# A change to a kernel

A Trainium2 kernel in Tile for eight cores. Each change is traced through the code before it is run; then its result is given, and at the end why.

## The inputs

From the reference program:

~~~python
D_MODEL = 2048
BATCH = 1
SEQ = 256
DEPTH = 2
CHUNK = 64
N_MIXERS = 2
HEAD_DIM = 64
N_HEADS = D_MODEL // HEAD_DIM
D_DECAY_LORA = max(32, int(round(1.8 * D_MODEL ** 0.5 / 32)) * 32)
D_AAA_LORA = max(32, int(round(1.8 * D_MODEL ** 0.5 / 32)) * 32)
D_GATE_LORA = max(32, int(round(0.6 * D_MODEL ** 0.8 / 32)) * 32)
D_FF = -(-8 * D_MODEL // (3 * 256)) * 256
Q_BLOCK = 128
RMS_EPS = 1e-6
GN_EPS = 64e-5
kernel_name = "rwkv7_fox_interleaved_hybrid"
_drawn_inputs = setup_float32
def setup_float32(seed: int = 0) -> dict:
    key = jax.random.key(0)
    ks = iter(jax.random.split(key, 40))
    D, H, N = D_MODEL, N_HEADS, HEAD_DIM
    nA = (DEPTH + N_MIXERS - 1) // N_MIXERS
    nB = DEPTH // N_MIXERS
    f32 = jnp.float32
    def nrm(shape, fan_in, scale=1.0):
        return scale * fan_in ** -0.5 * jax.random.normal(next(ks), shape, f32)
    def gain(shape):
        return 1.0 + 0.02 * jax.random.normal(next(ks), shape, f32)
    def unif(shape, lo, hi):
        return jax.random.uniform(next(ks), shape, f32, lo, hi)
    def small(shape, scale):
        return scale * jax.random.normal(next(ks), shape, f32)
    return {
        "x": jax.random.normal(next(ks), (BATCH, SEQ, D), f32),
        "a_norm_g": gain((nA, D)),
        "a_mix": unif((nA, 6, D), 0.0, 1.0),
        "a_w_rkv": nrm((nA, 3, D, D), D),
        "a_w0": unif((nA, D), -6.5, -1.5),
        "a_w1": nrm((nA, D, D_DECAY_LORA), D),
        "a_w2": nrm((nA, D_DECAY_LORA, D), D_DECAY_LORA, 0.5),
        "a_a0": small((nA, D), 0.1),
        "a_a1": nrm((nA, D, D_AAA_LORA), D),
        "a_a2": nrm((nA, D_AAA_LORA, D), D_AAA_LORA, 0.5),
        "a_g1": nrm((nA, D, D_GATE_LORA), D),
        "a_g2": nrm((nA, D_GATE_LORA, D), D_GATE_LORA),
        "a_k_k": 0.85 + small((nA, D), 0.05),
        "a_k_a": 1.0 + small((nA, D), 0.05),
        "a_r_k": small((nA, H, N), 0.1),
        "a_lnx_g": gain((nA, D)),
        "a_lnx_b": small((nA, D), 0.02),
        "a_w_o": nrm((nA, D, D), D),
        "b_norm_g": gain((nB, D)),
        "b_w_in": nrm((nB, D, 4 * D + 3 * H), D),
        "b_b_f": unif((nB, H), 1.0, 5.0),
        "b_qn_g": gain((nB, N)),
        "b_kn_g": gain((nB, N)),
        "b_on_g": gain((nB, D)),
        "b_w_o": nrm((nB, D, D), D),
        "f_norm_g": gain((DEPTH, D)),
        "f_w_gu": nrm((DEPTH, D, 2 * D_FF), D),
        "f_w_d": nrm((DEPTH, D_FF, D), D_FF),
        "final_g": gain((D,)),
    }
def setup_float32(seed=0):
    import zlib
    import numpy as np
    out = dict(_drawn_inputs(seed))
    spreads = {}
    factors = {'a_w1': 4.608,
     'a_w2': 4.52,
     'a_lnx_g': 4.463,
     'a_lnx_b': 2.922,
     'b_norm_g': 4.427,
     'b_qn_g': 8.0,
     'b_kn_g': 8.0,
     'b_on_g': 6.878,
     'f_norm_g': 2.859,
     'final_g': 2.737}
    for name, (base, spread) in spreads.items():
        noise = np.random.default_rng([zlib.crc32(name.encode()), seed]).standard_normal(out[name].shape)
        drawn = base * np.exp(spread * noise) if base else spread * noise
        out[name] = __import__('jax').numpy.asarray(drawn.astype(out[name].dtype))
    for name, factor in factors.items():
        out[name] = (out[name] * factor).astype(out[name].dtype)
    return out
def setup_inputs():
    return {k: jnp.asarray(v).astype(jnp.bfloat16) for k, v in setup_float32(0).items()}
~~~

## The kernel

This version passes the check below. Parts that the changes do not touch are left out, as marked.

~~~python
import math
import numpy as np
import ml_dtypes
import concourse.bass as bass
from concourse import mybir
F32 = mybir.dt.float32
F32R = mybir.dt.float32r
F16 = mybir.dt.float16
BF16 = mybir.dt.bfloat16
A = mybir.AluOpType
AF = mybir.ActivationFunctionType
AX = mybir.AxisListType
KAPPA = 0.5 * math.exp(-0.5)
EIGHT = ("core_a", "core_b", "hbm")
def input_shard_spec():
    e = EIGHT
    col = (None, e)
    return {
        "a_w_rkv": (None, None, None, e),
# ... lines 20 to 70 left out
(I_TRI, I_SH, I_E, I_BO, I_ST, I_IN, I_P16T, I_O16, I_O32, I_P16, I_NEG, I_ONE) = range(12)
def kernel(tc, ins, outs):
    nc = tc.nc
    V, S, P, T = nc.vector, nc.scalar, nc.gpsimd, nc.tensor
    out = outs[0]
    x = ins["x"]
# ... lines 77 to 83 left out
    import contextlib
    es = contextlib.ExitStack()
    cst = es.enter_context(tc.sbuf_pool(name="cst", bufs=1))
    wring = es.enter_context(tc.sbuf_pool(name="wring", bufs=12))
    ex = es.enter_context(tc.sbuf_pool(name="ex", bufs=1))
    wk = es.enter_context(tc.sbuf_pool(name="wk", bufs=2))
    psA = es.enter_context(tc.psum_pool(name="psA", bufs=4))
    psS = [es.enter_context(tc.psum_pool(name=f"psS{i}", bufs=2)) for i in range(2)]
    def pacc(shape, dt=F32):
        return psA.tile(shape, dt, name="acc")
    def psm(hf, shape, dt=F32):
        return psS[hf].tile(shape, dt, name=f"sm{hf}")
    es_x = contextlib.ExitStack()
    mixp = es_x.enter_context(tc.sbuf_pool(name="mixp", bufs=1))
    es_in = contextlib.ExitStack()
    xin = es_in.enter_context(tc.sbuf_pool(name="xin", bufs=1))
    D = nc.sync.dma_start
    xt = [xin.tile([128, 2048], BF16, name=f"xt{hf}") for hf in range(2)]
    gB = xin.tile([128, 2048], BF16, name="gB")
    cea = cst.tile([128, 3, 128], BF16, name="cea")
    mix96 = xin.tile([96, 128], BF16, name="mix96")
    lw = xin.tile([128, 16, 56], BF16, name="lw")
# ... lines 106 to 117 stand in the diff
    P.dma_start(out=w2a[0:96, 0:256], in_=ins["a_w2"][0])
    P.dma_start(out=w2a[0:96, 256:512], in_=ins["a_a2"][0])
    P.dma_start(out=w2a[96:97, 0:256], in_=ins["a_w0"][0:1, :])
    P.dma_start(out=w2a[96:97, 256:512], in_=ins["a_a0"][0:1, :])
    for i, ap in enumerate([ins["a_k_k"][0, :], ins["a_k_a"][0, :]]):
        P.dma_start(out=prm[:, i, :], in_=ap.partition_broadcast(128))
# ... lines 124 to 129 stand in the diff
            d = nc.sync.dma_start(out=dst, in_=src)
            if len(w_dmas) >= W:
# ... lines 132 to 137 stand in the diff
        view = src2d.rearrange("(k p) c -> p k c", p=128)[:, 8 * kh:8 * kh + 8, c0 if isinstance(c0, slice) else bass.ds(c0, n)]
        t_ = wload(lambda t_: [(t_[:, 0:8 * n].rearrange("p (k c) -> p k c", k=8), view)], W=W)
        return t_[:, 0:8 * n].rearrange("p (k c) -> p k c", k=8)
    cpk = cst.tile([128, 12, 128], BF16, name="cpk")
# ... lines 142 to 159 left out
    V.memset(mhalf[:], -0.5)
    V.memset(S0bd[:].bitcast(F32), 0.0)
    for hf in range(2):
# ... lines 163 to 168 stand in the diff
    def consts2():
        mv = mixT[:].rearrange("p (a k) -> p a k", a=6)
        for a0, c0, n in ((3, 0, 12), (4, 12, 12), (5, 24, 32)):
            P.tensor_tensor(lws[:, :, c0:c0 + n], lw[:, :, c0:c0 + n], mv[:, a0, :].unsqueeze(2).broadcast_to([128, 16, n]), A.mult)
    def consts3():
        P.tensor_copy(cr[:, 0:2, :], cea[:, 1:3, :])
        P.tensor_copy(cf[:, 2, :], cea[:, 0, :])
    def consts4():
        P.tensor_copy(cr[:, 2:4, :], cpk[:, I_SH:I_E + 1, :])
        P.tensor_copy(cf[:, 0, :], cpk[:, I_TRI, :])
        P.tensor_copy(cf[:, 1, :], cpk[:, I_BO, :])
        P.tensor_copy(cf[:, 3, :], cpk[:, I_ONE, :])
        P.tensor_copy(indr[:], ccol[:, 4:8])
        P.tensor_scalar(kah[:], prm[:, 1, :], 0.5, 0.0, A.mult, A.add)
    def params2():
        D(out=cpk[:].rearrange("p a b -> p (a b)"), in_=c_packed[:, :])
        D(out=g2[:], in_=ins["a_g2"][0].rearrange("(k p) c -> p k c", p=128))
    def params2b():
        for i, ap in enumerate([ins["a_r_k"][0].rearrange("h n -> (h n)"), ins["a_lnx_g"][0, :], ins["a_lnx_b"][0, :]]):
            D(out=prm[:, 2 + i, :], in_=ap.partition_broadcast(128))
        for hf in range(2):
            D(out=xres[hf][:], in_=x[0, bass.ds(pid * 16 + 128 * hf, 16), :].rearrange("t (g c) -> (t g) c", g=8))
        for i, ap in enumerate([ins["f_norm_g"][0, :], ins["b_norm_g"][0, :], ins["f_norm_g"][1, :], ins["final_g"][:]]):
            src = ap.rearrange("(g c) -> g c", g=8)
            D(out=gw[:, i, :], in_=bass.AP(tensor=src.tensor, offset=src.offset, ap=[[0, 16], [256, 8], [1, 256]]))
    def params3():
        D(out=selb[:], in_=c_sel[:, :])
        D(out=fxp[:, 0, :], in_=ins["b_qn_g"][0, :].partition_broadcast(128))
        D(out=fxp[:, 1, :], in_=ins["b_kn_g"][0, :].partition_broadcast(128))
        D(out=onb[:], in_=ins["b_on_g"][0, :].partition_broadcast(128))
        D(out=bfb[:], in_=ins["b_b_f"][0, :].partition_broadcast(128))
# ... lines 200 to 208 left out
    def rsqrt(dst, src, n):
        P.tensor_tensor(dst, src, mhalf[:, 0:n], A.pow)
# ... lines 211 to 216 left out
    hT = mixp.tile([128, 16, 258], F16, name="hT")
    xx = mixp.tile([128, 16, 256], F16, name="xx")
    stat = [dict(), dict()]
    def hview(hf, k):
        return hT[:, k, 2 + 128 * hf:130 + 128 * hf]
    def norm_sq(hf):
        junk = xin.tile([128, 2048], F16, name="junk")
        ss2 = xin.tile([128, 2], F32, name=f"ssx{hf}")
        for q in range(2):
            sl = slice(1024 * q, 1024 * q + 1024)
            S.activation(junk[:, sl], xt[hf][:, sl], AF.Square, accum_out=ss2[:, q:q + 1])
# ... lines 228 to 234 stand in the diff
        ss = wk.tile([128, 1], F32, name="ss")
        V.tensor_tensor(ss[:], ss2[:, 0:1], ss2[:, 1:2], A.add)
        V.tensor_scalar(ss[:], ss[:], 1.0 / 2048, 1e-6, A.mult, A.add)
        rs = wk.tile([128, 1], F32, name="rs")
        rsqrt(rs[:], ss[:], 1)
        dg = xin.tile([128, 128], F16, name=f"dg{hf}")
        V.tensor_scalar(dg[:], idh[:], rs[:], None, A.mult)
        stat[hf]["dg"] = dg
    def norm_T(hf):
        xg, dg = stat[hf]["xg"], stat[hf]["dg"]
        t0 = 2 + 128 * hf
        for q in range(4):
# ... lines 247 to 253 stand in the diff
            sl = slice(8 * q, 8 * q + 8)
            V.tensor_tensor(xx[:, sl, t0:t0 + 128], hT[:, sl, t0 + 1:t0 + 129], hT[:, sl, t0 + 2:t0 + 130], A.subtract)
    xm = [None] * 3
    def mix_tiles():
        for j in (1, 2, 0):
            xm[j] = [wring.tile([128, 2048], F16, name="w")[:].rearrange("p (k t) -> p k t", k=8) for _ in range(2)]
    def xmv(j, hf, k):
        return xm[j][k // 8][:, k % 8, 128 * hf:128 * hf + 128]
    def mix_add(j, hf):
        t0 = 128 * hf
        for q in range(2):
            v_ = xm[j][q][:, :, t0:t0 + 128]
            V.tensor_tensor(v_, v_, hT[:, 8 * q:8 * q + 8, t0 + 2:t0 + 130], A.add)
    def mix_k(hf):
        for k in range(16):
            V.tensor_scalar(xmv(1, hf, k), xx[:, k, 128 * hf:128 * hf + 128], mixT[:, 16 + k:17 + k], None, A.mult)
    def mix_v(k0, k1):
        for k in range(k0, k1):
            S.activation(xm[2][k // 8][:, k % 8, :], xx[:, k, :], AF.Copy, scale=mixT[:, 32 + k:33 + k])
    def mix_r(k0, k1):
# ... lines 274 to 279 stand in the diff
            T.matmul(lp[hf][:, 0:56], hview(hf, k), lw[:, k, :], start=(k == 0), stop=False)
    def lora_x(hf):
        for k in range(16):
            T.matmul(lp[hf][:, 0:56], xx[:, k, 128 * hf:128 * hf + 128], lws[:, k, :], start=False, stop=(k == 15))
    def lora_send(hf):
        cc = cc_holder["cc"]
        p = lp[hf]
        ls = wk.tile([128, 56], F16, name="ls")
        th = wk.tile([128, 32], F32, name="lth")
# ... lines 289 to 295 stand in the diff
    st = [dict(), dict()]
    acc3 = [None] * 3
    def proj(j, hf, wr, split=False):
        if acc3[j] is None:
            acc3[j] = pacc([128, 512])
        dst = acc3[j][:, 256 * hf:256 * hf + 256]
        st[hf]["rkv"[j]] = dst
# ... lines 303 to 310 stand in the diff
        d = st[hf]
        p = psm(hf, [128, 4, 256], F16)
        lc = wk.tile([128, 2, 8, 12], F16, name="lc")
        lg = wk.tile([128, 8, 32], F16, name="lgc")
        V.tensor_copy(lc[:], lab[hf][:, :, 0:24].rearrange("p r (j c) -> p j r c", j=2))
        P.tensor_copy(lg[:], lab[hf][:, :, 24:56])
        for q in range(2):
# ... lines 318 to 329 stand in the diff
        T.matmul(c[:, 0:256], cr[:, 0, :], th[:, 0:256], start=True, stop=True)
        T.matmul(c[:, 256:512], cr[:, 1, :], th[:, 0:256], start=True, stop=True)
        S.copy(lt[:, 2:4, :], p[:, 2:4, 0:128])
        e1 = sc.tile([128, 256], F32, name="e1")
        e2 = sc.tile([128, 256], F32, name="e2")
        e3 = sc.tile([128, 256], F32, name=f"e3{hf}")
        S.activation(e2[:], c[:, 0:256], AF.Exp, bias=ccol[:, 1:2], scale=KAPPA)
# ... lines 337 to 342 stand in the diff
        def sct(shape, dt, nm):
            return sc.tile(shape, dt, name=f"{nm}{hf}")
        e1, e2, e3 = d["e"]
        kp = d["k"]
        tha = f(d["th"][:, 256:512])
# ... lines 348 to 352 left out
        V.scalar_tensor_tensor(m[:], tha, -1.0, kah[:], A.add, A.mult)
        ss = wk.tile([128, 4], F32, name="ss4")
        V.tensor_reduce(ss[:], h4(sq[:]), AX.X, A.add)
# ... lines 356 to 359 left out
        V.scalar_tensor_tensor(k2[:], m[:], 1.0, kp, A.add, A.mult)
# ... lines 361 to 363 left out
        at = sp.tile([128, 256], F32, name="at")
        V.scalar_tensor_tensor(at[:], kk[:], -1.0, e1[:], A.mult, A.mult)
        V.scalar_tensor_tensor(kk[:], tha, 1.0, kk[:], A.add, A.mult)
# ... lines 367 to 372 stand in the diff
            sl = slice(128 * q, 128 * q + 128)
            T.transpose(p1[:, q, 1, :], f(kt[:, sl]), cf[:, 2, :])
        for q in range(2):
            sl = slice(128 * q, 128 * q + 128)
            T.transpose(p2[:, q, :], at[:, sl], cf[:, 2, :])
        for q in range(2):
            sl = slice(128 * q, 128 * q + 128)
            T.transpose(p1[:, q, 0, :], f(bt[:, sl]), cf[:, 2, :])
        ar = sct([128, 2, 2, 128], F32R, "ar")
        bk = sct([128, 2, 2, 128], F32R, "bk")
        d["ar"], d["bk"] = ar, bk
# ... lines 384 to 389 stand in the diff
        At, Ta, Tb, Tm, W = mt("At"), mt("Ta"), mt("Tb"), mt("Tm"), mt("W")
        Ak, Rb, Rk = mt("Ak"), mt("Rb"), mt("Rk")
        d["At"], d["Ak"], d["Rb"], d["Rk"] = At, Ak, Rb, Rk
        G = [slice(0, 2), slice(2, 4)]
        def evac(dst, src, e):
            (V.tensor_copy if e else S.copy)(dst, src)
        def outer(l, lc_, r_, rc):
            ps = [psm(hf, [128, 2, 128]) for _ in range(2)]
# ... lines 398 to 402 left out
        d["outer"], d["G"] = outer, G
        def grp(p_, e, lhs, rhs, extra=None):
            for i in (2 * e, 2 * e + 1):
                T.matmul(p_[:, i, :], lhs[:, i, :], rhs[:, i, :], start=True, stop=extra is None)
# ... lines 407 to 412 stand in the diff
        ps = outer(bk, 0, ar, 0)
        for e in range(2):
            V.tensor_tensor(Xt[:, G[e], :], ps[e][:], mask(I_P16T, 2), A.mult)
        for e in range(2):
            V.tensor_tensor(At[:, G[e], :], ps[e][:], mask(I_ST, 2), A.mult)
# ... lines 418 to 478 stand in the diff
        return 2 * (h % 2) + h // 2
    def scan_rv(hf, sc):
        d = st[hf]
        sp = sc
        def sct(shape, dt, nm):
            return sc.tile(shape, dt, name=f"{nm}{hf}")
        ar, bk, outer, G = d["ar"], d["bk"], d["outer"], d["G"]
        rp = d["r"]
        e3 = d["e"][2]
        ps = outer(bk, 1, ar, 0)
        for e in range(2):
            V.tensor_tensor(d["Ak"][:, G[e], :], ps[e][:], mask(I_ST, 2), A.mult)
        v16 = sct([128, 256], F16, "v16")
        S.copy(v16[:], d["v"])
        d["v16"] = v16
        if hf == 0:
            v32 = sct([128, 256], F32R, "v32")
            P.tensor_copy(v32[:], v16[:])
            d["v32"] = v32
        yield
        rkw = sp.tile([128, 256], F32, name="sq")
        P.tensor_tensor(rkw[:], d["k2"][:], prm[:, 2, :], A.mult)
        rt = sp.tile([128, 256], F32, name="m")
        V.tensor_tensor(rt[:], rp, e3[:], A.mult)
        V.tensor_tensor(rkw[:], rp, rkw[:], A.mult)
        bon = wk.tile([128, 4], F32, name=f"bon{hf}")
        V.tensor_reduce(bon[:], h4(rkw[:]), AX.X, A.add)
        p1 = psm(hf, [128, 2, 128])
        for q in range(2):
            T.transpose(p1[:, q, :], rt[:, 128 * q:128 * q + 128], cf[:, 2, :])
        S.copy(ar[:, :, 1, :], p1[:])
        bv = sct([128, 256], F32, "bv")
        P.tensor_tensor(h4(bv[:]), h4(v16[:]), bc(bon[:], 64), A.mult)
        P.tensor_tensor(bv[:], bv[:], prm[:, 4, :], A.add)
        d["bv"] = bv
        yield
        for dst, c in (("Rb", 0), ("Rk", 1)):
            ps = outer(bk, c, ar, 1)
            for e in range(2):
                V.tensor_tensor(d[dst][:, G[e], :], ps[e][:], mask(I_IN, 2), A.mult)
        yield
    def scan_out(hf, sc, y_hold):
        d = st[hf]
        def sct(shape, dt, nm):
            return sc.tile(shape, dt, name=f"{nm}{hf}")
        ar, v16, T5, At = d["ar"], d["v16"], d["T5"], d["At"]
        if hf == 1:
            state_in()
            yield
        pr = psm(hf, [128, 256])
        for h in range(4):
            sl = slice(64 * h, 64 * h + 64)
            if hf == 1:
                o = 64 * (h % 2)
                T.matmul(pr[:, sl], ar[:, h // 2, 0, :], S0bd[:, h // 2, o:o + 64], start=True, stop=False)
            T.matmul(pr[:, sl], d["Ak"][:, hx(h), :], v16[:, sl], start=(hf == 0), stop=True)
        R = sct([128, 256], F16, "R")
        S.copy(R[:], pr[:])
        yield
        pz = psm(hf, [128, 256])
        for h in range(4):
            sl = slice(64 * h, 64 * h + 64)
            T.matmul(pz[:, sl], T5[:, hx(h), :], R[:, sl], start=True, stop=True)
        U = sct([128, 256], F16, "U")
        S.copy(U[:], pz[:])
        yield
        pw = psm(hf, [128, 256])
        for h in range(4):
            sl = slice(64 * h, 64 * h + 64)
            T.matmul(pw[64:128, sl], At[0:64, hx(h), 64:128], U[0:64, sl], start=True, stop=True)
        Wz = sct([128, 256], F16, "Wz")
        S.copy(Wz[64:128, :], pw[64:128, :])
        yield
        pu = psm(hf, [128, 256])
        for h in range(4):
            sl = slice(64 * h, 64 * h + 64)
            T.matmul(pu[64:128, sl], T5[64:128, hx(h), 64:128], Wz[64:128, sl], start=True, stop=True)
        V.tensor_tensor(U[64:128, :], pu[64:128, :], U[64:128, :], A.add)
        yield
        py_ = psm(hf, [128, 256])
        for h in range(4):
            sl = slice(64 * h, 64 * h + 64)
            if hf == 1:
                o = 64 * (h % 2)
                T.matmul(py_[:, sl], ar[:, h // 2, 1, :], S0bd[:, h // 2, o:o + 64], start=True, stop=False)
            T.matmul(py_[:, sl], d["Rk"][:, hx(h), :], v16[:, sl], start=(hf == 0), stop=False)
            T.matmul(py_[:, sl], d["Rb"][:, hx(h), :], U[:, sl], start=False, stop=True)
        yt = sct([128, 256], F32, "k2")
        S.copy(yt[:], py_[:])
        if hf == 0:
            U32 = sct([128, 256], F32R, "U32")
            P.tensor_copy(U32[:], U[:])
            pst = psm(hf, [128, 2, 128])
            for q in range(2):
                sl = slice(128 * q, 128 * q + 128)
                T.matmul(pst[:, q, :], d["kt"][:, sl], d["v32"][:, sl], start=True, stop=False)
                T.matmul(pst[:, q, :], d["bt"][:, sl], U32[:, sl], start=False, stop=True)
            sraw = sc.tile([128, 2, 128], F32, name="sraw")
            S.copy(sraw[:], pst[:])
            d["sraw"] = sraw
        yield
        lt = lorT[hf]
        pg = psm(hf, [128, 256])
# ... lines 582 to 590 left out
        V.tensor_scalar(vs[:], mvr[:, :, 1:2].rearrange("p a b -> p (a b)"), 64e-5, None, A.add)
# ... lines 592 to 596 left out
        V.tensor_tensor(yt[:], yt[:], d["bv"][:], A.add)
# ... lines 598 to 600 left out
        yield
    def state_in():
        pf = psm(1, [128, 2, 2])
        for q in range(2):
            sl = slice(128 * q, 128 * q + 128)
            T.matmul(pf[:, q, :], st[0]["th"][:, sl], indr[:, 0:2], start=True, stop=False)
            T.matmul(pf[:, q, :], st[1]["th"][:, sl], indr[:, 2:4], start=False, stop=True)
# ... lines 608 to 613 left out
    def out_proj(hf, yh, wo):
        p = psm(hf, [128, 8, 128], F16)
        for q in range(2):
            T.transpose(p[:, q, :], yh[:, 128 * q:128 * q + 128], idh[:])
# ... lines 618 to 631 stand in the diff
        cc.remote_dma_broadcast_einops(rsb[hf][:], par[hf][:], remote_sem=s_,
                                       rearrange="R (S t) (g c) -> S (t g) R c", sizes={"c": 256})
        cc.wait_inc(s_, 16, acquire=[rsb[hf][:]])
    def combine(hf, gi, on_pe):
        r = rsb[hf]
        xn = wk.tile([128, 256], F32, name=f"xn{hf}")
        if on_pe:
            ps1 = psm(hf, [128, 512])
            for R in range(8):
                T.matmul(ps1[:, 0:256], idh[:], r[:, R, :], start=(R == 0), stop=(R == 7))
            V.tensor_tensor(xn[:], ps1[:, 0:256], xres[hf][:], A.add)
        else:
            s1 = wk.tile([128, 4, 256], F32, name="s1", bufs=1)
            V.tensor_tensor(s1[:], r[:, 0:4, :], r[:, 4:8, :], A.add)
            V.tensor_tensor(s1[:, 0:2, :], s1[:, 0:2, :], s1[:, 2:4, :], A.add)
            V.tensor_tensor(s1[:, 0, :], s1[:, 0, :], s1[:, 1, :], A.add)
            V.tensor_tensor(xn[:], s1[:, 0, :], xres[hf][:], A.add)
# ... lines 649 to 652 left out
        xg = wk.tile([128, 256], F32, name="xgc")
        P.tensor_tensor(xg[:], xn[:], gw[:, gi, :], A.mult)
        yield
        p = psm(hf, [128, 512])
        T.matmul(p[:, 0:1], cf[:, 1, :], ss[:], start=True, stop=True)
        s2 = wk.tile([128, 1], F32, name="ss2")
        V.tensor_scalar(s2[:], p[:, 0:1], 1.0 / 2048, 1e-6, A.mult, A.add)
        rs = wk.tile([128, 1], F32, name="rs")
        rsqrt(rs[:], s2[:], 1)
        yield xg, rs
    def xchg(hf, gi, on_pe=False):
        cc = cc_holder["cc"]
        for v_ in combine(hf, gi, on_pe):
            if v_ is None:
                yield
        xg, rs = v_
        hh = wk.tile([128, 256], F16, name="hh")
        V.tensor_scalar(hh[:], xg[:], rs[:], None, A.mult)
        yield
        p = psm(hf, [128, 8, 128], F16)
        for q in range(2):
            T.transpose(p[:, q, :], hh[:, 128 * q:128 * q + 128], idh[:])
        sd = wk.tile([128, 256], F16, name="sd")
        V.tensor_copy(sd[:].rearrange("p (q g t) -> p q t g", q=2, g=8), p[:, 0:2, :].rearrange("p q (t g) -> p q t g", g=8))
        s_ = nsem()
        cc.remote_dma_broadcast_einops(agb[hf][0][:], sd[:], remote_sem=s_, repeat="R p f -> S p R f")
        cc.wait_inc(s_, 16, acquire=[agb[hf][0][:]])
        yield
# ... lines 681 to 684 left out
    def ffn(hf, wg, wu, acts):
        for b in range(3):
            p = pacc([128, 2, 2, 128])
            M = 128
            for j in range(2):
# ... lines 690 to 692 left out
                for gu, w in ((0, wg), (1, wu)):
                    for k in range(16):
                        T.matmul(p[0:m, j, gu, :], w[c][k // 8][:, k % 8, o:o + m], hk(hf, k), start=(k == 0), stop=(k == 15))
                    yield
            a = wk.tile([128, 2, 128], F16, name=f"act{b}")
            t_ = wk.tile([128, 2, 128], F32, name="tht")
            groups = [(128, slice(0, 2))] if b < 2 else [(128, slice(0, 1)), (64, slice(1, 2))]
            for m, sl in groups:
                S.activation(t_[0:m, sl, :], p[0:m, sl, 0, :], AF.Tanh, scale=0.5)
                V.scalar_tensor_tensor(t_[0:m, sl, :], t_[0:m, sl, :], 1.0, p[0:m, sl, 0, :], A.add, A.mult)
                V.tensor_tensor(a[0:m, sl, :], t_[0:m, sl, :], p[0:m, sl, 1, :], A.mult)
            acts.append(a)
    def ffn_down(hf, acts, wd):
        for n in range(4):
            a = pacc([128, 512])
# ... lines 708 to 715 left out
    def fox_proj(hf, wi, wsm, fx):
        d = st[hf]
        pf = psm(hf, [128, 512])
# ... lines 719 to 721 left out
        S.copy(hc[:, 1, :, :].rearrange("p g (r t) -> p g r t", r=8), src[:, 1])
# ... lines 723 to 726 left out
        V.tensor_tensor(xf[:], pf[:, 0:4], bfb[:], A.add)
        al = wk.tile([128, 8], F32, name=f"al{hf}")
        S.activation(al[:], pf[:, 4:12], AF.Tanh, scale=0.5)
        V.tensor_scalar(al[:], al[:], 0.5, 0.5, A.mult, A.add)
# ... lines 731 to 735 left out
        ls = fx.tile([128, 4], F32, name=f"lsg{hf}")
        V.scalar_tensor_tensor(ls[:], xf[:], 0.0, ab[:], A.min, A.subtract)
        d["ls"] = ls
        kv = fx.tile([128, 512], F32R, name=f"kv{hf}")
        d["kv"] = kv
        d["vg"], d["qk"] = pacc([128, 512]), pacc([128, 512])
        for n, (j, p, c0) in enumerate(((1, d["qk"], 256), (2, d["vg"], 0), (0, d["qk"], 0), (3, d["vg"], 256))):
            for i in range(16):
                k = i // 8 + 2 * (i % 8)
                T.matmul(p[:, c0:c0 + 256], hc[:, k % 2, k // 2, :], wi[j][k // 8][:, k % 8, :], start=(i == 0), stop=(i == 15))
                if i == 7:
                    yield
            if n == 0:
                pc = psm(hf, [128, 512])
                T.matmul(pc[:, 0:4], cf[:, 0, :], ls[:], start=True, stop=(hf == 0))
                if hf == 1:
                    T.matmul(pc[:, 0:4], cf[:, 3, :], st[0]["ls"][:], start=False, stop=True)
# ... lines 753 to 764 left out
    def fox_post(hf, fx):
# ... lines 766 to 779 left out
        P.tensor_tensor(vh[:], t1[:, 256:512], f(kv[:, 256:512]), A.add)
        d["vh"] = vh
        s8 = wk.tile([128, 8], F32, name="s8")
        V.tensor_reduce(s8[:], h4(sq[:]), AX.X, A.add)
        V.tensor_scalar(s8[:], s8[:], 1.0 / 64, 1e-6, A.mult, A.add)
# ... lines 785 to 791 left out
        V.scalar_tensor_tensor(tg[:], tg[:], 1.0, onh[:], A.add, A.mult)
        qkh = fx.tile([128, 512], F16, name="qkh")
        V.tensor_tensor(h4(qkh[:]), h4(qkf[:]), bc(r8[:], 64), A.mult)
        yield
        pt = psm(hf, [128, 8, 128], F16)
        for q in range(4):
            T.transpose(pt[:, q, :], qkh[:, 128 * q:128 * q + 128], idh[:])
        qkT = fx.tile([128, 4, 128], F16, name=f"qkT{hf}")
        V.tensor_copy(qkT[:], pt[:, 0:4, :])
        d["qkT"] = qkT
        yield
    def fox_attn(hf, fx, hold):
# ... lines 804 to 808 left out
        ps_ = [psm(hf, [128, 2, nb, 128]) for _ in range(2)]
# ... lines 810 to 821 left out
        for h2 in range(2):
            p = ps_[h2]
            nm = wk.tile([128, 2], F32, name="nm")
            V.tensor_reduce(nm[:], p[:].rearrange("p a b c -> p a (b c)"), AX.X, A.max, negate=True)
# ... lines 826 to 828 left out
        yield
        pt = psm(hf, [128, 4, 2, 128], F16)
        for h in range(4):
            for kb in range(nb):
                T.transpose(pt[:, h, kb, :], pr[:, h, kb, :], idh[:])
        V.tensor_copy(pTs[:, :, 0:nb, :], pt[:, :, 0:nb, :])
        yield
        po = psm(hf, [128, 256])
        for h in range(4):
            sl = slice(64 * h, 64 * h + 64)
            for kb in range(nb):
                T.matmul(po[:, sl], pTs[:, h, kb, :], st[kb]["vh"][:, sl], start=(kb == 0), stop=(kb == nb - 1))
# ... lines 841 to 847 left out
        V.tensor_reduce(s4[:], h4(sq[:]), AX.X, A.add)
        V.tensor_scalar(s4[:], s4[:], 1.0 / 64, 1e-6, A.mult, A.add)
# ... lines 850 to 855 left out
        yield
    def final(hf, on_pe=False):
        cc = cc_holder["cc"]
        for v_ in combine(hf, 3, on_pe):
            if v_ is None:
                yield
        xg, rs = v_
        ob = wk.tile([128, 256], BF16, name="ob")
        V.tensor_scalar(ob[:], xg[:], rs[:], None, A.mult)
# ... lines 865 to 868 left out
        D(out=out[0, 128 * hf:128 * hf + 128, :].rearrange("(r t) (g c) -> (t g) r c", r=8, g=8), in_=fin)
        yield
    def weave(main, side, pts):
        n = 0
        for _ in main:
            n += 1
            for _ in range(pts.count(n)):
                next(side, None)
        for _ in side:
            pass
    def drain(g):
        for _ in g:
            pass
    def load_gu(l):
        g_, u_ = [], []
        for c0, n in ((0, 256), (256, 256), (512, 192)):
            for lst, base in ((g_, 0), (u_, 5632)):
                lst.append([wload_cols(ins["f_w_gu"][l], kh, pid * 704 + (base + c0), n) for kh in range(2)])
        return g_, u_
    def load_wd(l):
        r = []
        for i in range(6):
            m = 128 if i < 5 else 64
            r.append(wload(lambda t_: [(t_[0:m, :], ins["f_w_d"][l, 128 * i:128 * i + m, :])]))
        return r
    shared = [b[0][:] for b in agb] + [b[:] for b in rsb] + [b[:] for b in lab]
    with tc.collective(replica_groups=GROUPS, shared_outs=shared, sems=NS) as cc:
        cc_holder["cc"] = cc
        ET = mybir.EngineType
        ALL = {ET.PE, ET.Activation, ET.DVE, ET.Pool}
# ... lines 899 to 965 stand in the diff
        wring2 = es.enter_context(tc.sbuf_pool(name="wring2", bufs=13, reuse_waits="tile"))
        fx = es.enter_context(tc.sbuf_pool(name="fx", bufs=1, reuse_waits="tile"))
        gqk = fx.tile([128, 8, 64], F32, name="gqk")
# ... lines 969 to 976 left out
        for h in range(4):
            P.tensor_scalar(gqk[:, h, :], fxp[:, 0, :], 0.125, 0.0, A.mult, A.add)
            P.tensor_copy(gqk[:, 4 + h, :], fxp[:, 1, :])
        P.tensor_scalar(onh[:], onb[:], 0.5, 0.0, A.mult, A.add)
# ... lines 981 to 983 left out
        for j in range(3):
            D(out=wsm[:, :, j, :], in_=ins["b_w_in"][0, :, :].rearrange("(k p) c -> p k c", p=128)[:, :, bass.ds(pid * 4 + (8192 + 32 * j), 4)])
        wi = [None] * 4
        for j in (1, 2, 0, 3):
            wi[j] = [wload_cols(ins["b_w_in"][0], kh, pid * 256 + 2048 * j, 256) for kh in range(2)]
        ffn_down(0, acts, wd)
        acts = []
        weave(ffn(1, wg, wu, acts), xchg(0, 1), [5, 7, 8, 9])
        ffn_down(1, acts, wd)
        ring[0] = wring
        wg, wu = load_gu(1)
        ring[0] = wring2
# ... lines 996 to 1008 stand in the diff
            next(fb)
# ... lines 1010 to 1016 stand in the diff
        ffn_down(0, acts, wd)
        acts = []
# ... lines 1019 to 1022 stand in the diff
~~~

## The check

Each version is built for the chip and then run in the instruction-level simulator with its race detector on. The run must end, and the outputs must be finite and agree with the reference within bounds. A version can fail by a data race, a semaphore race, a deadlock, NaN or inf, wrong values, a read of memory that it has not written, or a refusal by the build. The simulator fills memory that was never written with NaN and refuses most reads of bytes that still belong to an earlier tile. Tile gives a tile its slot at its first write; tiles of one tag take their slots in the order in which the code first writes them, while other ready work may be reordered; a deadlock over slots is found when the kernel is built.

## Change 1, to the kernel above

~~~diff
--- before.py
+++ after.py
@@ -106,12 +106,13 @@
     w2a = cst.tile([97, 512], BF16, name="w2a")
     prm = cst.tile([128, 5, 256], BF16, name="prm")
     ccol = cst.tile([128, 8], F32, name="ccol")
+    D(out=xt[0][:, 0:1024], in_=x[0, 0:128, 0:1024])
+    S.dma_start(out=xt[0][:, 1024:2048], in_=x[0, 0:128, 1024:2048])
     for q in range(2):
-        D(out=xt[0][:, 1024 * q:1024 * q + 1024], in_=x[0, 0:128, 1024 * q:1024 * q + 1024])
-    S.dma_start(out=gB[:], in_=ins["a_norm_g"][0, :].partition_broadcast(128))
+        S.dma_start(out=gB[:, 1024 * q:1024 * q + 1024], in_=ins["a_norm_g"][0, 1024 * q:1024 * q + 1024].partition_broadcast(128))
     D(out=cea[:].rearrange("p a b -> p (a b)"), in_=c_early[:, :])
     D(out=mix96[:], in_=ins["a_mix"][0].rearrange("a (k c) -> (a k) c", c=128))
-    S.dma_start(out=xt[1][:], in_=x[0, 128:256, :])
+    D(out=xt[1][:], in_=x[0, 128:256, :])
     for nm, c0, n in (("a_w1", 0, 12), ("a_a1", 12, 12), ("a_g1", 24, 32)):
         D(out=lw[:, :, c0:c0 + n], in_=ins[nm][0].rearrange("(k p) c -> p k c", p=128))
     P.dma_start(out=ccol[:], in_=c_cols[:, :])
@@ -124,6 +125,10 @@
     pid = nc.sync.partition_id()
     w_dmas = []
     ring = [wring]
+    gate = [None]
+    def after(d, ins_):
+        tc.add_manual_dep(d.ins, ins_.ins.name, mybir.DependencyInfo(mybir.DependencyClass.Sync, mybir.DependencyReason.DATA),
+                          reason="let an exchange go first")
     def wload(parts, W=3):
         t_ = ring[0].tile([128, 2048], BF16, name="w")
         for dst, src in parts(t_):
@@ -132,6 +137,9 @@
                 tc.add_manual_dep(d.ins, w_dmas[-W].ins.name,
                                   mybir.DependencyInfo(mybir.DependencyClass.Sync, mybir.DependencyReason.DATA),
                                   reason="bound the weight loads in flight")
+            if gate[0] is not None:
+                after(d, gate[0])
+                gate[0] = None
             w_dmas.append(d)
         return t_
     def wload_cols(src2d, kh, c0, n, W=3):
@@ -163,6 +171,7 @@
         V.memset(lorT[hf][96:97, 0:2, :], 1.0)
     def consts1():
         V.tensor_copy(idh[:], cea[:, 0, :])
+    def consts1b():
         pm = pacc([128, 1024], BF16)
         T.transpose(pm[:, 0:96], mix96[:], cea[0:96, 0, 0:96])
         V.tensor_copy(mixT[:], pm[:, 0:96])
@@ -228,7 +237,9 @@
         stat[hf]["ss2"] = ss2
     def norm_g(hf):
         xg = xin.tile([128, 2048], F16, name=f"xg{hf}")
-        V.tensor_tensor(xg[:], xt[hf][:], gB[:], A.mult)
+        for q in range(2):
+            sl = slice(1024 * q, 1024 * q + 1024)
+            V.tensor_tensor(xg[:, sl], xt[hf][:, sl], gB[:, sl], A.mult)
         stat[hf]["xg"] = xg
     def norm_rs(hf):
         ss2 = stat[hf]["ss2"]
@@ -247,7 +258,7 @@
             p = pacc([128, 4, 128])
             for k in range(4):
                 T.matmul(p[:, k, :], xg[:, 512 * q + 128 * k:512 * q + 128 * k + 128], dg[:], start=True, stop=True)
-            (V.tensor_copy if q % 2 else S.copy)(hT[:, 4 * q:4 * q + 4, t0:t0 + 128], p[:])
+            (V.tensor_copy if q % 2 and hf == 0 else S.copy)(hT[:, 4 * q:4 * q + 4, t0:t0 + 128], p[:])
     def shift(hf):
         t0 = 128 * hf
         for q in range(2):
@@ -274,6 +285,7 @@
         for k in range(k0, k1):
             P.tensor_scalar(xm[0][k // 8][:, k % 8, :], xx[:, k, :], mixT[:, k:k + 1], 0.0, A.mult, A.add)
     lp = [None, None]
+    lsg = [None, None]
     def lora_h(hf):
         lp[hf] = psm(hf, [128, 512])
         for k in range(16):
@@ -289,7 +301,7 @@
         S.activation(ls[:, 0:12], p[:, 0:12], AF.Tanh)
         S.activation(th[:], p[:, 24:56], AF.Tanh, scale=0.5)
         V.tensor_copy(ls[:, 12:24], p[:, 12:24])
-        V.tensor_scalar(ls[:, 24:56], th[:], 0.5, 0.5, A.mult, A.add)
+        lsg[hf] = V.tensor_scalar(ls[:, 24:56], th[:], 0.5, 0.5, A.mult, A.add)
         s_ = nsem()
         cc.remote_dma_broadcast_einops(lab[hf][:], ls[:], remote_sem=s_, repeat="R p f -> S p R f")
         cc.wait_inc(s_, 16, acquire=[lab[hf][:]])
@@ -303,8 +315,12 @@
         if split:
             for k in range(16):
                 T.matmul(dst, hview(hf, k), wr[j][k // 8][:, k % 8, :], start=(k == 0), stop=False)
+                if k % 4 == 3:
+                    yield
         for k in range(16):
             T.matmul(dst, xmv(j, hf, k), wr[j][k // 8][:, k % 8, :], start=(k == 0 and not split), stop=(k == 15))
+            if k % 4 == 3:
+                yield
     def mask(i, n):
         return cpk[:, i:i + 1, :].broadcast_to([128, n, 128])
     def lora2(hf, sc):
@@ -318,12 +334,14 @@
             T.transpose(p[0:96, q, 0:128], lc[:, q, :, :], idh[:])
         lt = lorT[hf]
         V.tensor_copy(lt[0:96, 0:2, :], p[0:96, 0:2, 0:128])
+        yield
         z = psm(hf, [128, 512])
         T.matmul(z[:, 0:256], lt[0:97, 0, :], w2a[:, 0:256], start=True, stop=True)
         T.matmul(z[:, 256:512], lt[0:97, 1, :], w2a[:, 256:512], start=True, stop=True)
         th = sc.tile([128, 512], F32R, name=f"th{hf}")
         S.activation(th[:], z[:], AF.Tanh, scale=0.5)
         d["th"] = th
+        yield
         for q in range(2):
             T.transpose(p[:, 2 + q, 0:128], lg[:, 4 * q:4 * q + 4, :], idh[:])
         c = psm(hf, [128, 512])
@@ -337,6 +355,7 @@
         S.activation(e1[:], c[:, 256:512], AF.Exp, bias=ccol[:, 2:3], scale=-KAPPA)
         S.activation(e3[:], c[:, 0:256], AF.Exp, bias=ccol[:, 0:1], scale=-KAPPA)
         d["e"] = e1, e2, e3
+        yield
     def scan_inv(hf, sc):
         d = st[hf]
         sp = sc
@@ -367,6 +386,7 @@
         bt = sct([128, 256], F32R, "bt")
         V.scalar_tensor_tensor(bt[:], kk[:], 0.5, e2[:], A.mult, A.mult)
         d["k2"], d["kt"], d["bt"] = k2, kt, bt
+        yield
         p1 = psm(hf, [128, 2, 2, 128])
         p2 = psm(hf, [128, 2, 128])
         for q in range(2):
@@ -384,6 +404,7 @@
         S.copy(ar[:, :, 0, :], p2[:])
         S.copy(bk[:, 0], p1[:, 0])
         V.tensor_copy(bk[:, 1], p1[:, 1])
+        yield
         def mt(nm):
             return sct([128, 4, 128], F16, nm)
         X, Xt, X2, X2t = mt("X"), mt("Xt"), mt("X2"), mt("X2t")
@@ -407,6 +428,14 @@
                 if extra is not None:
                     T.matmul(p_[:, i, :], idh[:], extra[:, i, :], start=False, stop=True)
         id2 = idh[:].unsqueeze(1).broadcast_to([128, 2, 128])
+        def both(p_, lhs, rhs, extra=None):
+            grp(p_, 0, lhs, rhs, extra)
+            grp(p_, 1, lhs, rhs, extra)
+        def out2(dst, p_):
+            S.copy(dst[:, 0:2, :], p_[:, 0:2, :])
+            V.tensor_copy(dst[:, 2:4, :], p_[:, 2:4, :])
+        def new():
+            return psm(hf, [128, 4, 128])
         ps = outer(ar, 0, bk, 0)
         for e in range(2):
             V.tensor_tensor(X[:, G[e], :], ps[e][:], mask(I_P16, 2), A.mult)
@@ -418,61 +447,55 @@
         for e in range(2):
             P.tensor_tensor(Ta[:, G[e], :], Xt[:, G[e], :], id2, A.add)
         yield
-        pq, pqt = psm(hf, [128, 4, 128]), psm(hf, [128, 4, 128])
+        pq, pqt = new(), new()
+        both(pq, Xt, X)
+        both(pqt, X, Xt)
+        out2(X2, pq)
+        out2(X2t, pqt)
+        yield
+        pq, pqt = new(), new()
+        both(pq, X2t, X2)
+        both(pqt, X2, X2t)
+        out2(X, pq)
+        out2(Xt, pqt)
+        yield
+        p8, pt = new(), new()
+        E8 = X2t
+        both(pt, X2, Ta, Ta)
+        out2(Tb, pt)
+        both(p8, Xt, X)
         for e in range(2):
-            grp(pq, e, Xt, X)
-            grp(pqt, e, X, Xt)
-            S.copy(X2[:, G[e], :], pq[:, G[e], :])
-            V.tensor_copy(X2t[:, G[e], :], pqt[:, G[e], :])
-        yield
-        pq, pqt = psm(hf, [128, 4, 128]), psm(hf, [128, 4, 128])
+            V.tensor_tensor(E8[:, G[e], :], p8[:, G[e], :], id2, A.add)
+        yield
+        pt = new()
+        both(pt, X, Tb, Tb)
+        out2(Ta, pt)
+        yield
+        pt, pm_ = new(), new()
+        both(pm_, Ta, E8)
+        out2(Tm, pm_)
+        both(pt, E8, Ta)
+        out2(Tb, pt)
+        yield
+        pw_ = new()
+        both(pw_, At, Tm)
         for e in range(2):
-            grp(pq, e, X2t, X2)
-            grp(pqt, e, X2, X2t)
-            S.copy(X[:, G[e], :], pq[:, G[e], :])
-            V.tensor_copy(Xt[:, G[e], :], pqt[:, G[e], :])
-        yield
-        p8, pt = psm(hf, [128, 4, 128]), psm(hf, [128, 4, 128])
-        E8 = X2t
+            V.tensor_tensor(W[:, G[e], :], pw_[:, G[e], :], mask(I_O16, 2), A.mult)
+        yield
+        pm_, pt = new(), new()
+        both(pm_, Tb, W, Tm)
+        out2(X, pm_)
+        both(pt, W, Tb, Tb)
+        out2(Ta, pt)
+        yield
+        pw_ = new()
+        both(pw_, At, X)
         for e in range(2):
-            grp(pt, e, X2, Ta, Ta)
-            S.copy(Tb[:, G[e], :], pt[:, G[e], :])
-            grp(p8, e, Xt, X)
-            V.tensor_tensor(E8[:, G[e], :], p8[:, G[e], :], id2, A.add)
-        yield
-        pt = psm(hf, [128, 4, 128])
-        for e in range(2):
-            grp(pt, e, X, Tb, Tb)
-            evac(Ta[:, G[e], :], pt[:, G[e], :], e)
-        yield
-        pt, pm_ = psm(hf, [128, 4, 128]), psm(hf, [128, 4, 128])
-        for e in range(2):
-            grp(pm_, e, Ta, E8)
-            grp(pt, e, E8, Ta)
-            V.tensor_copy(Tm[:, G[e], :], pm_[:, G[e], :])
-            S.copy(Tb[:, G[e], :], pt[:, G[e], :])
-        yield
-        pw_ = psm(hf, [128, 4, 128])
-        for e in range(2):
-            grp(pw_, e, At, Tm)
-            V.tensor_tensor(W[:, G[e], :], pw_[:, G[e], :], mask(I_O16, 2), A.mult)
-        yield
-        pm_, pt = psm(hf, [128, 4, 128]), psm(hf, [128, 4, 128])
-        for e in range(2):
-            grp(pm_, e, Tb, W, Tm)
-            grp(pt, e, W, Tb, Tb)
-            evac(X[:, G[e], :], pm_[:, G[e], :], e)
-            S.copy(Ta[:, G[e], :], pt[:, G[e], :])
-        yield
-        pw_ = psm(hf, [128, 4, 128])
-        for e in range(2):
-            grp(pw_, e, At, X)
             V.tensor_tensor(W[:, G[e], :], pw_[:, G[e], :], mask(I_O32, 2), A.mult)
         yield
-        pt = psm(hf, [128, 4, 128])
-        for e in range(2):
-            grp(pt, e, W, Ta, Ta)
-            evac(Tb[:, G[e], :], pt[:, G[e], :], e)
+        pt = new()
+        both(pt, W, Ta, Ta)
+        out2(Tb, pt)
         d["T5"] = Tb
         yield
     def hx(h):
@@ -618,14 +641,16 @@
         yT = wk.tile([128, 2, 128], F16, name="yT")
         V.tensor_copy(yT[:], p[:, 0:2, :])
         for n in range(4):
-            a = pacc([128, 512])
+            a = psm(hf, [128, 512])
             for q in range(2):
                 T.matmul(a[:], yT[:, q, :], wo[q][:, 512 * n:512 * n + 512], start=(q == 0), stop=(q == 1))
             if n % 2:
                 V.tensor_copy(par[hf][:, 512 * n:512 * n + 512], a[:])
             else:
                 S.copy(par[hf][:, 512 * n:512 * n + 512], a[:])
+            yield
         scatter(hf)
+        yield
     def scatter(hf):
         cc = cc_holder["cc"]
         s_ = nsem()
@@ -899,67 +924,91 @@
         wr = [None] * 3
         wr[1] = [wload_cols(ins["a_w_rkv"][0, 1], kh, 0, 256, W=6) for kh in range(2)]
         wr[2] = [wload_cols(ins["a_w_rkv"][0, 2], kh, 0, 256, W=6) for kh in range(2)]
+        mix_tiles()
+        es_m = contextlib.ExitStack()
+        es_m.enter_context(tc.manual_schedule(engines=ALL))
+        V.memset(hT[:, :, 1:2], 0.0)
+        consts1()
+        consts3()
+        norm_sq(0)
+        norm_g(0)
+        norm_rs(0)
+        norm_T(0)
+        consts1b()
+        norm_sq(1)
+        norm_g(1)
+        shift(0)
+        consts2()
+        lora_h(0)
+        norm_rs(1)
+        mix_k(0)
+        norm_T(1)
+        lora_x(0)
+        lora_h(1)
+        lora_send(0)
+        gate[0] = lsg[0]
+        wr[0] = [wload_cols(ins["a_w_rkv"][0, 0], kh, 0, 256, W=6) for kh in range(2)]
         params2()
-        wr[0] = [wload_cols(ins["a_w_rkv"][0, 0], kh, 0, 256, W=6) for kh in range(2)]
         params2b()
-        mix_tiles()
-        sc = None
-        with tc.manual_schedule(engines=ALL):
-            V.memset(hT[:, :, 1:2], 0.0)
-            consts1()
-            consts3()
-            norm_sq(0)
-            norm_g(0)
-            norm_rs(0)
-            norm_sq(1)
-            norm_g(1)
-            consts2()
-            norm_T(0)
-            norm_rs(1)
-            shift(0)
-            lora_h(0)
-            mix_k(0)
-            norm_T(1)
-            lora_h(1)
-            shift(1)
-            lora_x(0)
-            lora_send(0)
-            mix_v(0, 8)
-            mix_r(0, 8)
-            proj(1, 0, wr, split=True)
-            mix_k(1)
-            lora_x(1)
-            lora_send(1)
-            mix_add(1, 1)
-            mix_v(8, 16)
-            mix_r(8, 16)
-            es_in.close()
-            sc = es_x.enter_context(tc.sbuf_pool(name="sc", bufs=1, reuse_waits="tile"))
-            proj(1, 1, wr)
-            consts4()
-            lora2(0, sc)
+        shift(1)
+        mix_v(0, 8)
+        mix_r(0, 8)
+        drain(proj(1, 0, wr, split=True))
+        lora_x(1)
+        mix_k(1)
+        lora_send(1)
+        gate[0] = lsg[1]
         wo = [wload(lambda t_, q=q: [(t_[:], ins["a_w_o"][0, 128 * q:128 * q + 128, :])]) for q in range(2)]
         params3()
+        es_in.close()
+        sc = es_x.enter_context(tc.sbuf_pool(name="sc", bufs=1, reuse_waits="tile"))
         yA, yB = [], []
-        drain(scan_inv(0, sc))
-        mix_add(2, 0)
-        proj(2, 0, wr)
-        mix_add(0, 0)
-        proj(0, 0, wr)
-        drain(scan_rv(0, sc))
-        lora2(1, sc)
-        mix_add(2, 1)
-        proj(2, 1, wr)
-        mix_add(0, 1)
-        proj(0, 1, wr)
+        def chain(*gs):
+            for g in gs:
+                for _ in g:
+                    yield
+        def mixq():
+            mix_v(8, 16)
+            yield
+            mix_r(8, 16)
+            yield
+            for hf in range(2):
+                for j in (2, 0):
+                    mix_add(j, hf)
+                    yield
+        def late(gf, *a):
+            for _ in gf(*a):
+                yield
+        def outs0():
+            yield from scan_out(0, sc, yA)
+            yield from out_proj(0, yA[0], wo)
+        def outs1():
+            yield from scan_out(1, sc, yB)
+            yield from out_proj(1, yB[0], wo)
+        streams = {
+            "A": chain(lora2(0, sc), scan_inv(0, sc)),
+            "G": chain(proj(1, 1, wr, split=True), proj(2, 0, wr), proj(0, 0, wr), proj(2, 1, wr), proj(0, 1, wr)),
+            "m": mixq(),
+            "r": scan_rv(0, sc),
+            "o": outs0(),
+            "B": chain(lora2(1, sc), scan_inv(1, sc)),
+            "q": scan_rv(1, sc),
+            "p": outs1(),
+            "x": xchg(0, 0, True),
+        }
+        def play(seq):
+            for c_ in seq.replace(" ", ""):
+                if c_ == "c":
+                    consts4()
+                else:
+                    next(streams[c_], None)
+        play("A GG A GG A c A mm GG A G G A m")
+        play("A GG m A GG A GG r A GG r A r B A mm B A G G B A GG B A GG")
+        play("o GG B o B o B o B o B o q B q o B o q B o B o B o B")
+        play("p p x p x p x p x p x p p")
         wg, wu = load_gu(0)
-        drain(scan_out(0, sc, yA))
-        out_proj(0, yA[0], wo)
-        drain(scan_inv(1, sc))
-        drain(scan_rv(1, sc))
-        drain(scan_out(1, sc, yB))
-        drain(xchg(0, 0, True))
-        out_proj(1, yB[0], wo)
+        for c_ in "ArGmoBqpx":
+            drain(streams[c_])
         acts = []
         weave(ffn(0, wg, wu, acts), xchg(1, 0), [3, 5, 7, 9])
         es_x.close()
@@ -996,13 +1045,9 @@
         weave(fox_proj(0, wi, wsm, fx), xchg(1, 1), [3, 4, 5, 6])
         wo2 = [wload(lambda t_, q=q: [(t_[:], ins["b_w_o"][0, 128 * q:128 * q + 128, :])]) for q in range(2)]
         oA, oB = [], []
-        def chain(*gs):
-            for g in gs:
-                for _ in g:
-                    yield
         weave(fox_proj(1, wi, wsm, fx), chain(fox_post(0, fx), fox_attn(0, fx, oA)), [1, 3, 4, 6, 7, 8])
         wd = load_wd(1)
-        out_proj(0, oA[0], wo2)
+        drain(out_proj(0, oA[0], wo2))
         xa = xchg(0, 2, True)
         fb = chain(fox_post(1, fx), fox_attn(1, fx, oB))
         for _ in range(3):
@@ -1010,7 +1055,7 @@
         next(xa)
         next(fb)
         drain(fb)
-        out_proj(1, oB[0], wo2)
+        drain(out_proj(1, oB[0], wo2))
         drain(xa)
         acts = []
         weave(ffn(0, wg, wu, acts), xchg(1, 2), [3, 5, 7, 9])
@@ -1019,4 +1064,5 @@
         weave(ffn(1, wg, wu, acts), final(0), [5, 7, 9])
         ffn_down(1, acts, wd)
         drain(final(1, True))
+        es_m.close()
     es.close()
~~~

### Trace

1. Hunks in order.
   - Input loads: `xt[0]` halves split over SP and ACT, `gB` in two halves, `xt[1]` moves to SP.
   - `gate`/`after`: a manual dependency for one weight DMA.
   - `consts1` is split; `consts1b` uses `pacc`, `mix96`, `mixT`.
   - `norm_g` goes in halves; `norm_T(1)` evacuates on ACT only.
   - `lsg` keeps a DVE instruction.
   - `proj`, `lora2`, `scan_inv` and `out_proj` gain yields; `out_proj` moves from tag `acc` to `sm{hf}`.
   - `both`, `out2`, `new` regroup the inverse.
   - The main body gains `play`, streams and a longer `manual_schedule`; the later callers drain `out_proj`.

2. Loads. `xt[0][:, 0:1024]` and `xt[0][:, 1024:2048]` together cover 2048 columns. The `gB` loop covers 0:1024 and 1024:2048, and `xt[1]` is whole. `norm_g` reads the same slices that the DMAs write. Both SP and ACT can issue plain DMAs, and neither casts. Closed.

3. Gate. Can `after(d, gate[0])` close a cycle? `gate[0] = lsg[0]` is set after `lora_send(0)` has run, so it is not None. The first `wr[0]` DMA then waits for `V.tensor_scalar(ls[:, 24:56], ...)`. That needs `lp[0]`, hence `lw`, `lws`, `hT` and `xx`, all loaded or computed before. None needs `wr[0]` or `cpk`. The second gate, `lsg[1]`, needs `lora_x(1)`; on PE that follows `proj(1, 0)`, which needs `wr[1]`, loaded ungated. The argument order matches the existing `tc.add_manual_dep(d.ins, w_dmas[-W].ins.name, ...)`. No cycle.

4. Prologue order. `consts1b` writes `mixT` before `consts2` and `mix_k(0)`. `shift(0)` reads `hT` columns 1:129 and 2:130; column 1 comes from the memset and 2:130 from `norm_T(0)`. `lora_x(0)` reads `xx` half 0 after `shift(0)`. `mix_v(0, 8)` reads `xx[:, k, :]`, both halves, after `shift(1)`. `lora_x(1)` and `mix_k(1)` also follow `shift(1)`. Each read has its writer earlier.

5. `mix_add(1, 1)` is gone. Is `proj(1, 1)` then missing the `hT` term? The stream passes `split=True`, so `hview(1, k)` against the weight is added in PSUM. The sum is equal to the former product on xx·mix + h. In `acc3[1]`, half 1's `start` clears the bank's bits, but half 0's group ended with `stop=(k == 15)` in `drain(proj(1, 0, wr, split=True))`; the Trainium skill's PSUM page says that only bits, not data, are cleared. Closed.

6. Stream counts. G has 8 + 4 + 4 + 4 + 4 = 24 steps. m has 2 + 4 = 6. A and B each have lora2 3 + scan_inv 12 = 15: `bt`, `ar/bk`, `Ta`, `X2`, `X`, `E8`, `Ta`, `Tm`, `W`, `X`, `W`, `T5`. r and q have 3. o has 6 + 5 = 11. p has 7 + 5 = 12.
   - First play: G reaches 8, so `proj(1,1)` is complete; m reaches 3; A reaches 6, with c after A3. `kah` from `consts4` is first read at A4. Fine.
   - Second play: the first GG is `proj(2,0)` steps 1 and 2, after `mix_add(2,0)` at m3. m4, `mix_add(0,0)`, precedes G13. G12 finishes v for half 0. The first r comes after G14: `d["r"]` was bound at G13, `d["v"]` is complete, and `Ak` exists since A6. The second r follows G16, so the product `rp * e3` sees the finished sum. The pair mm gives `mix_add(2,1)` and `mix_add(0,1)` before G17. A gains 9, to 15, so `d["T5"]` is set before the first o.
   - Third play: GG brings G to 24 before any q. The first q comes when B has passed step 6, so `ar`, `bk`, `outer` and `Ak` exist for half 1. B ends at 15 before the first p, which reads `d["T5"]`. o ends with `scatter(0)` before the first x reads `rsb[0]`.
   The drains finish p; x has already ended in the fourth play. No generator reads a key or a sum too early.

7. PSUM slots, tag `sm0`/`sm1`, two each. In manual order, a tile held over a yield may starve another. `lora2` holds `p` over two yields while `z` and then `c` are made; `z` ends at `S.activation(th[:], z[:], ...)`, so `c` takes its slot. During A1–A3 only G (`acc`) and `consts4` run beside it; during B1–B3 the neighbours A, G and m use `sm0`, `acc` or none. Every printed step of `scan_inv`, `scan_rv` and `scan_out` evacuates before its yield, so alternating A with r, or B with q, never leaves a slot held. `out_proj`'s `p` ends at `V.tensor_copy(yT[:], p[:, 0:2, :])`, and each `a` ends within its n step. x uses `sm0` after o is over, while p uses `sm1`. The tag `acc` has four slots and `acc3` holds three for the phase; nothing else in the streams uses it, since `out_proj` moved away. No slot cycle.

8. Pair order: `p8, pt = new(), new()` writes `pt` first. Slots are given at first write, and both tiles fit in two slots. In the same step, E8 = `X2t` is overwritten only after the former step's `both(pq, X2t, X2)`; program order and Tile's tracking hold it. Step 8's `both(pm_, Ta, E8)` and `both(pt, E8, Ta)` read before `Ta` is rewritten, and `Tm`, `Tb` get the same products as before. The groups inside a bank run one after another, so `start` harms no open sum. ACT and DVE reading halves of one bank in `out2` are serialized by Tile's bank tracking.

9. SBUF tags without a suffix, `bufs=1`. `e1` and `e2` of half 0 are last read at A4 (`at`, `bt`); half 1 writes them at B3, long after. `at` of half 0 ends at A5, before B4. `sq` and `m` in `scan_rv(0)` end at r2, before B4; half 1 uses them again at q2, after B4. `yt` reuses `k2{hf}` after `rkw` has read `d["k2"]` in the same half. The held `rs` and `xgc` of `combine` take one of two `wk` slots. Lines left out in `scan_inv` and `scan_out` may name more tags; they cannot be checked.

10. Tag `w`, 12 slots. First writes are `wr[1]` 2, `wr[2]` 2, `xm[1]` 2, `wr[0]` 2, `xm[2]` 2, `xm[0]` 2: exactly 12. The `wo` pair is traced before `proj(1,1)`, so must it wait for a release that is traced later? It waits on SP for `wr[1]` or `xm[1]`, released at G8. The work up to G8 needs no SP transfer traced after `wo`, because `cpk`, `prm` and `g2` loads are traced before it. `load_gu(0)` likewise waits for `wo`, freed by p's drain, which runs on other engines; SP is not in `ALL`. No cycle shows.

11. `es_in.close()` follows the last reads of `lw`, `lws` and `xg`; `sc` opens with `reuse_waits="tile"`. Exchanges: every core sends before its own `cc.wait_inc`, in one order, and each takes a fresh `nsem()`. Moving `xchg(0, 0)` among p's steps gives the same order on all eight cores.

12. Later phases now in program order. `vg` and `qk` of both halves fill the four `acc` slots, and `out_proj(0)` no longer wants one. `xa` uses `sm0`, `fb` uses `sm1`. All `out_proj` calls are iterated: two in streams, two under `drain`. `es_m.close()` comes inside the collective. Nothing stalls in the printed lines.

13. Weighing. No fault was met. The riskiest access is scan_rv(0)'s read of the `acc3[0]` sum between proj steps; the second play's GG before the second r, bringing G to 16, closes it. The remaining doubt is a slot cycle through unprinted lines under the longer manual schedule. The forecast is a pass.

Verdict before the run: it passes the check (chance of passing: 82 in 100).

### Result

The version passed the check.

## Why change 1 passed

A near version read memory that it had not written, or went out of bounds:

~~~text
concourse.bass_interp.WorkerFailure: Worker process crashed during simulation: 1 (exit code 1), 2 (exit code 1), 3 (exit code 1), 4 (exit code 1), 5 (exit code 1), 6 (exit code 1), 7 (exit code 1), 8 (exit code 1)
Worker 1 raised RuntimeError: Attempt to read data for sbuf tensor xx_183 (id: 45) accessed memory that's partially uninitialized
(The other workers' errors are in this exception's `raised`, and on stderr.)
~~~

From that version to this one:

~~~diff
--- before.py
+++ after.py
@@ -951,7 +951,7 @@
         params2()
         params2b()
+        shift(1)
         mix_v(0, 8)
         mix_r(0, 8)
-        shift(1)
         drain(proj(1, 0, wr, split=True))
         lora_x(1)
~~~

The order that could most easily have broken is `shift(1)` against the partial mixes. `shift(hf)` writes `xx[:, sl, t0:t0 + 128]`, so `shift(0)` fills columns 0 to 127 and `shift(1)` columns 128 to 255. But `mix_v(0, 8)` on ScalarE and `mix_r(0, 8)` on GpSimd each read `xx[:, k, :]`, all 256 columns of k 0 to 7. In the version that passed, `shift(1)` is traced just before both, after `norm_T(1)` has written the second half of `hT`; Tile then makes the readers wait for those DVE writes.

In the near version `shift(1)` stood after `mix_r(0, 8)`. At that point only half 0 of `xx` had a writer, which fits "sbuf tensor xx_183" being "partially uninitialized". The message names no instruction; the reader is likely `mix_v(0, 8)` or `mix_r(0, 8)`, since `lora_x(0)` and `mix_k(0)` take columns 0 to 127 only. Tile's tracking cannot help: it orders accesses as they are traced, so a write traced later becomes a write after a read. The rule comes from the code's order and the message. The kernel before the change also called `shift(1)` ahead of both mixes.

On a chip. No chip run of this version is shown, and a pass in the simulator leaves that open.

The trace in hindsight. The forecast was right. Step 4 decided it: `mix_v(0, 8)` reads both halves of `xx`, after `shift(1)`. Step 13 named another access as riskiest, but its G16 count holds.

Step 10 is false in "exactly 12". Before the `wo` loads only 10 `w` tiles are first written; `xm[2][1]` and `xm[0][1]` are first written by `mix_v(8, 16)` and `mix_r(8, 16)` in the first `play`. So `wo` takes places 11 and 12, and "It waits on SP for `wr[1]` or `xm[1]`" is wrong: the 13th and 14th tiles wait, for the first halves of `wr[1]` and `xm[1]`, last read at G6. The pass settles the slot-cycle doubt for the build. Steps 7 and 9 relied partly on left-out lines.

To carry over. When a hand-ordered schedule moves a producer that fills a tile half by half, compare the columns each later reader takes with the columns already written at that point in the trace; a reader of the whole tile must follow the last half's writer.
